# A change to a kernel

A Trainium2 kernel in raw Bass. Each change is traced through the code before it is run; then its result is given, and at the end why.

## The inputs

From the reference program:

~~~python
D_MODEL = 1024
BATCH = 1
SEQ = 512
DEPTH = 2
DEC_BATCH = 8
DEC_SEQ = 4
PAST_LEN = 1024
PAGE_SIZE = 128
DN_HEADS = 4
DN_DK = 128
DN_DV = 128
DN_CONV = 4
DN_CHUNK = 64
SW_QHEADS = 8
SW_KVHEADS = 2
SW_HD = 64
SW_GROUP = SW_QHEADS // SW_KVHEADS
WINDOW = 128
DN_QK_W = DN_HEADS * DN_DK
DN_V_W = DN_HEADS * DN_DV
CONV_DIM = 2 * DN_QK_W + DN_V_W
SW_Q_W = SW_QHEADS * SW_HD
SW_KV_W = SW_KVHEADS * SW_HD
MIX_W = DN_V_W + SW_Q_W
OFF_Z = CONV_DIM
OFF_B = OFF_Z + DN_V_W
OFF_A = OFF_B + DN_HEADS
OFF_SQ = OFF_A + DN_HEADS
OFF_SK = OFF_SQ + SW_Q_W
OFF_SV = OFF_SK + SW_KV_W
IN_DIM = OFF_SV + SW_KV_W
PK_HEADS = 8
N_KEYS = 128
N_EXPERTS = N_KEYS * N_KEYS
PK_QDIM = 256
PK_HALF = PK_QDIM // 2
PK_TOPK = 16
PEER_BLOCK = 128
EPS = 1e-6
kernel_name = 'hymba_deltanet_swa_sink_peer_adaln_step'
_drawn_inputs = setup_inputs
def setup_inputs(seed: int = 0) -> dict:
    key = jax.random.key(seed)
    ks = jax.random.split(key, 26)
    f32 = jnp.float32
    def nrm(k, shape, scale):
        return jax.random.normal(k, shape, f32) * scale
    n_buf = min(WINDOW, PAST_LEN)
    dt = jnp.exp(jax.random.uniform(ks[20], (DEPTH, DN_HEADS), f32, math.log(1e-3), math.log(1e-1)))
    return {
        'x_prompt': nrm(ks[0], (BATCH, SEQ, D_MODEL), 1.0),
        'x_sample': nrm(ks[1], (DEC_BATCH, DEC_SEQ, D_MODEL), 1.0),
        'state_delta': nrm(ks[2], (DEPTH, DEC_BATCH, DN_HEADS, DN_DK, DN_DV), 0.05),
        'state_conv': nrm(ks[3], (DEPTH, DEC_BATCH, DN_CONV - 1, CONV_DIM), 1.0),
        'cache_swa_k': nrm(ks[4], (DEPTH, DEC_BATCH, n_buf, SW_KVHEADS, SW_HD), 1.0),
        'cache_swa_v': nrm(ks[5], (DEPTH, DEC_BATCH, n_buf, SW_KVHEADS, SW_HD), 1.0),
        'c_prompt': nrm(ks[6], (BATCH, D_MODEL), 1.0),
        'c_sample': nrm(ks[7], (DEC_BATCH, D_MODEL), 1.0),
        'norm1_g': 1.0 + nrm(ks[8], (DEPTH, D_MODEL), 0.02),
        'norm2_g': 1.0 + nrm(ks[9], (DEPTH, D_MODEL), 0.02),
        'final_norm_g': 1.0 + nrm(ks[10], (D_MODEL,), 0.02),
        'w_ada': nrm(ks[11], (DEPTH, D_MODEL, 6 * D_MODEL), 0.5 * D_MODEL ** -0.5),
        'b_ada': nrm(ks[12], (DEPTH, 6 * D_MODEL), 0.01),
        'w_in': nrm(ks[13], (DEPTH, D_MODEL, IN_DIM), D_MODEL ** -0.5),
        'conv_w': nrm(ks[14], (DEPTH, DN_CONV, CONV_DIM), DN_CONV ** -0.5),
        'dn_a_log': jnp.log(jax.random.uniform(ks[15], (DEPTH, DN_HEADS), f32, 1.0, 16.0)),
        'dn_dt_bias': dt + jnp.log(-jnp.expm1(-dt)),
        'dn_norm_g': 1.0 + nrm(ks[16], (DEPTH, DN_DV), 0.02),
        'sw_sinks': nrm(ks[17], (DEPTH, SW_QHEADS), 0.5),
        'w_out': nrm(ks[18], (DEPTH, MIX_W, D_MODEL), MIX_W ** -0.5),
        'peer_wq': nrm(ks[19], (DEPTH, D_MODEL, PK_HEADS * PK_QDIM), D_MODEL ** -0.5),
        'peer_keys': nrm(ks[21], (DEPTH, PK_HEADS, 2, N_KEYS, PK_HALF), PK_HALF ** -0.5),
        'peer_u': nrm(ks[22], (DEPTH, N_EXPERTS, D_MODEL), D_MODEL ** -0.5),
        'peer_v': nrm(ks[23], (DEPTH, N_EXPERTS, D_MODEL), 0.5),
    }
def setup_inputs(seed=0):
    import zlib
    import numpy as np
    out = dict(_drawn_inputs(seed))
    spreads = {}
    factors = {'norm2_g': 3.242,
     'final_norm_g': 2.912,
     'b_ada': 2.787,
     'dn_norm_g': 6.074,
     'sw_sinks': 8.0}
    for name, (base, spread) in spreads.items():
        noise = np.random.default_rng([zlib.crc32(name.encode()), seed]).standard_normal(out[name].shape)
        drawn = base * np.exp(spread * noise) if base else spread * noise
        out[name] = __import__('jax').numpy.asarray(drawn.astype(out[name].dtype))
    for name, factor in factors.items():
        out[name] = (out[name] * factor).astype(out[name].dtype)
    return out
~~~

## The kernel

This version passes the check below. Parts that the changes do not touch are left out, as marked.

~~~python
from contextlib import ExitStack
import concourse.bass as bass
from concourse import mybir
F32 = mybir.dt.float32
U32 = mybir.dt.uint32
ALU = mybir.AluOpType
ACT = mybir.ActivationFunctionType
AX = mybir.AxisListType.X
P = 128
L = 2
D = 1024
KC = D // P
TILES = 4
UNITS = TILES + 1
NB, SLOTS = 8, 16
HIST = 3
H = 4
CH = 12
QH, HD = 8, 64
NKEY = 128
PKH = 8
TOPK = 16
NEXP = NKEY * NKEY
EXPERTS = PKH * TOPK
EPS = 1e-6
MISC = 264
LEVELS = 7
G = 2
R = 4
LAG = 2
PG = EXPERTS // G
SG = PG // 4
LG = TILES * PG + SG
CHUNKS = ["mod_a", "conv0", "conv1", "conv2", "swq", "z", "misc", "state", "cache",
          "wo0", "wo1", "mod_b", "wq0", "wq1", "wq2", "wq3", "keys"]
BIG = {"conv0": 0, "conv1": 1, "conv2": 2, "swq": 3, "z": 4, "wo0": 5, "wo1": 6,
       "wq0": 7, "wq1": 8, "wq2": 9, "wq3": 10}
PER_UNIT = dict(
# ... lines 39 to 46 left out
AHEAD = dict(x_mid=16, x_stored=16, idx_taken=1, x_out=1, keys_ps=1, wq_ps=1)
SEAMS = dict(norm1=1, conv0=1, conv1=1, conv2=1, swq=1, z=2, misc=2, qkv=2, qk=2, decay=2, kk=2,
             **{f"{at}{i}": 1 for i in range(LEVELS) for at in ("half", "level")},
             rhs=2, state=2, scores=3, softmax=3, pv=2, wo=2, norm2=2, wq0=1, wq1=1, wq2=1, wq3=1,
             keys=2, top0=2, top1=2, top2=1, top3=2, top4=2, top5=2)
assert sum(SEAMS.values()) == PG
DVE_STEPS = {"prompt": 61, "batch": 63}
ACT_STEPS = {"prompt": 1, "batch": 2}
def trunk(nc, ins, outs):
    with ExitStack() as ctx:
        def sb(name, shape, dt=F32):
            return ctx.enter_context(nc.sbuf_tensor(name, shape, dt))
        def ps(name, shape):
            return ctx.enter_context(nc.psum_tensor(name, shape, F32))
        def sem(name):
            return ctx.enter_context(nc.semaphore(name))
        W = sb("W", [P, 2, 4096])
        ubuf = sb("ubuf", [P, R, G, D])
        vbuf = sb("vbuf", [P, R, G, D])
        x = sb("x", [P, D])
        h = sb("h", [P, D])
        hz = sb("hz", [P, 2 * NB * 144])
        h2 = hz[:, 0:D]
        Z = hz[:, :].rearrange("p (i z) -> p i z", i=2)
# ... lines 71 to 74 left out
        qkv = sb("qkv", [P, CH, P])
        decay = sb("decay", [P, H, P])
        X, XT, AT = (uT[:, 4 * i:4 * i + 4, HIST:HIST + P] for i in range(3))
        BT = sb("BT", [P, H, P])
        U1 = sb("U1", [P, H, P])
        QK = sb("QK", [P, H, P])
        S = sb("S", [P, H, P])
# ... lines 82 to 86 left out
        J = sb("J", [P, 2, 2048])
# ... lines 88 to 110 left out
        lcon = sb("lcon", [P, 4 + 4 + 8 + P + 1])
# ... lines 112 to 114 left out
        level = [masks[:, (4 + i) * P:(5 + i) * P] for i in range(LEVELS)]
# ... lines 116 to 120 left out
        def sm(n):
            at_[0] += n
            return small[:, at_[0] - n:at_[0]]
# ... lines 124 to 128 left out
        B = [ps(f"B{i}", [P, 512]) for i in range(6)]
        ACC = [ps(f"ACC{i}", [P, 512]) for i in range(2)]
# ... lines 131 to 133 left out
        layer_in, reset, p_stored = sem("layer_in"), sem("reset"), sem("p_stored")
# ... lines 135 to 141 left out
        bounce_out, bounce_in, cache_out = sem("bounce_out"), sem("bounce_in"), sem("cache_out")
        x0_in = sem("x0_in")
        dve_order, act_order, pool_order, settled = sem("dve_order"), sem("act_order"), sem("pool_order"), sem("settled")
        u_in = [sem(f"u_in{i}") for i in range(R)]
        v_in = [sem(f"v_in{i}") for i in range(R)]
        dots, gelu_sb, ag_sb, diag_sb, v_acc = sem("dots"), sem("gelu_sb"), sem("ag_sb"), sem("diag_sb"), sem("v_acc")
        c_in, wa_in, ba_in = sem("c_in"), [sem("wa_in0"), sem("wa_in1")], sem("ba_in")
        c_silu, mod_ps, mod_sum, mod_sb, mod_out = sem("c_silu"), sem("mod_ps"), sem("mod_sum"), sem("mod_sb"), sem("mod_out")
        V, A, T = nc.vector, nc.scalar, nc.tensor
        def spread(ap, n):
            return ap.unsqueeze(2).to_broadcast([P, ap.shape[1], n])
        def again(ap, n):
            return ap.unsqueeze(1).to_broadcast([P, n, ap.shape[1]])
        def wslot(chunk):
            return W[:, CHUNKS.index(chunk) % 2, :]
        def blocks(chunk):
            return wslot(chunk).rearrange("p (j k n) -> p j k n", j=4, k=KC)
        def cols(chunk):
            return wslot(chunk).rearrange("p (k n) -> p k n", k=KC)
        misc_w = wslot("misc")[:, 0:KC * MISC].rearrange("p (k n) -> p k n", k=KC)
        keys_w = wslot("keys")[:, 0:2048].rearrange("p (j n) -> p j n", j=16)
        SS = wslot("state").rearrange("p (b h d) -> p b h d", b=NB, h=H)
# ... lines 164 to 171 left out
        PT = J[:, 1, :].rearrange("p (j n) -> p j n", j=16)
        qpT = PT
        ET = U1
        RHS = BT
        fin = W[:, :, :].rearrange("p i (r d) -> p (i r) d", d=D)
        h3 = lambda ap: ap.rearrange("p (h n) -> p h n", h=H)
        arena = ubuf[:, :, :, :].rearrange("p a g d -> p (a g d)")
        mod9 = arena[0:9, 0:6 * D]
        bada9 = vbuf[0:9, :, :, :].rearrange("p a g d -> p (a g d)")[:, 0:6 * D]
        ng9 = hz[0:9, 0:D]
        ng9b = hz[0:9, D:2 * D]
        cT = small[:, 128:128 + 72]
        block = ctx.enter_context(nc.Block())
        def steps(eng, dense, peer, before=None, after=None):
            def both(kind, layer, tile, peer_kind=None):
                groups = peer(peer_kind, layer, tile - 1, layer * UNITS + tile - 1) if peer_kind else iter(())
                seams = []
                for seam in dense(kind, layer, tile, layer * UNITS + tile):
                    seams.append(seam)
                    for _ in range(SEAMS[seam]):
                        next(groups, None)
                assert seams == list(SEAMS), seams
                for _ in groups:
                    pass
            with eng.Fori(0, L) as layer:
                if before:
                    before(layer)
                both("prompt", layer, 0)
                with eng.Fori(1, TILES) as tile:
                    both("prompt", layer, tile, "prompt")
                if after:
                    after(layer)
                both("batch", layer, TILES, "prompt")
                for _ in peer("batch", layer, TILES, layer * UNITS + TILES):
                    pass
        def waiter(eng, u):
            def wait(name, n):
                eng.wait_ge(s[name], u * PER_UNIT[name] + AHEAD.get(name, 0) + n)
            return wait
        @block.sync
        def _(sp):
            def settle():
                sp.sem_inc(settled, 1)
            sp.dma_start(outs["xbuf"][0], ins["xs"]).then_inc(x0_in, 16)
            sp.dma_start(cT, ins["cT"]).then_inc(c_in, 16)
            sp.dma_start(ident[:], ins["ident"]).then_inc(const_in, 16)
            sp.dma_start(iota[:], ins["iota"]).then_inc(const_in, 16)
            sp.dma_start(sel[:], ins["sel"]).then_inc(sel_in, 16)
            for l in range(L):
                if l:
                    sp.wait_ge(mod_out, 16 * l)
                    settle()
                sp.dma_start(bada9, ins["b_ada"][l].partition_broadcast(9)).then_inc(ba_in, 16)
                sp.dma_start(ng9, ins["g1n"][l].partition_broadcast(9)).then_inc(ba_in, 16)
                sp.dma_start(ng9b, ins["g2n"][l].partition_broadcast(9)).then_inc(ba_in, 16)
                for j in range(12):
                    n = 12 * l + j
                    if n >= 2:
                        sp.wait_ge(mod_ps, n - 1)
                    sp.dma_start(W[:, n % 2, :], ins["w_ada"][l, j]).then_inc(wa_in[n % 2], 16)
                sp.wait_ge(mod_sb, l + 1)
                sp.dma_start(outs["mod"][l], mod9).then_inc(mod_out, 16)
            sp.wait_ge(mod_out, 16 * L)
            sp.wait_ge(x0_in, 16)
            def layer_start(layer):
                sp.wait_ge(s["x_stored"], 16 + 16 * UNITS * layer)
                settle()
                sp.dma_start(lcon[:], ins["lcon"][layer]).then_inc(layer_in, 16)
                sp.dma_start(cw[:], ins["cw"][layer]).then_inc(layer_in, 16)
            def prompt_end(layer):
                last = waiter(sp, layer * UNITS + TILES - 1)
                last("x_mid", 16)
                settle()
                last("tail_kept", 1)
                settle()
                last("kv_kept", 1)
                settle()
                sp.dma_start(outs["delta_p"][layer], S[:]).then_inc(p_stored, 16)
                sp.dma_start(outs["conv_p"][layer], uT[:, :, 0:HIST]).then_inc(p_stored, 16)
                sp.dma_start(outs["kv_p"][layer], kvtok[:, 0, :]).then_inc(p_stored, 16)
                sp.dma_start(hist, ins["hist"][layer]).then_inc(hist_in, 16)
            def dense(kind, layer, tile, u):
                wait = waiter(sp, u)
                batch = kind == "batch"
                wait("x_mid", 0)
                settle()
                sp.dma_start(x[:], outs["xbuf"][layer, tile]).then_inc(s["x_in"], 16)
                sp.dma_start(masks[:], ins["masks"][tile]).then_inc(s["masks_in"], 16)
                freed = dict(mod_a=("h_normed", 1), conv0=("conv_ps", 1), conv1=("conv_ps", 2),
                             conv2=("conv_ps", 3), swq=("swq_ps", 1), z=("z_ps", 1),
                             misc=("misc_ps", 1), wo0=("wo_ps", 1), wo1=("wo_ps", 2),
                             mod_b=("h2_sb", 1), wq0=("wq_ps", 1), wq1=("wq_ps", 2),
                             wq2=("wq_ps", 3), cache=("pv_ps", 1), before0=("keys_ps", 0), before1=("wq_ps", 0))
                last = ["before0", "before1"]
                seams = iter(SEAMS)
                for c in CHUNKS:
                    i = CHUNKS.index(c) % 2
                    if c == "conv1":
                        yield next(seams)
                    if c in ("state", "cache") and not batch:
                        continue
                    if last[i] == "state":
                        sp.wait_ge(s_stored, 16 * (layer + 1))
                    else:
                        wait(*freed[last[i]])
                    settle()
                    if last[i] == "mod_b":
                        sp.dma_start(outs["xbuf"][layer + 1, tile], x[:]).then_inc(s["x_mid"], 16)
                    last[i] = c
                    if c in BIG:
# ... lines 282 to 290 left out
                    else:
# ... lines 292 to 294 left out
                        src = mod_rows(layer, batch, rows[0] * D, n)
                    sp.dma_start(dst, src).then_inc(w_in[c], 16)
                    if c == "state":
                        sp.wait_ge(tails_sb, layer + 1)
                        settle()
                        sp.dma_start(outs["conv_s"][layer], tails).then_inc(tails_stored, 16)
                    if c == "cache":
                        sp.wait_ge(sup_sb, 4 * (layer + 1))
                        settle()
                        sp.dma_start(outs["delta_s"][layer], SS).then_inc(s_stored, 16)
                if batch:
                    for n, cache in enumerate(("k", "v")):
                        sp.dma_start(outs[cache + "_s"][layer, :, 0:P - 4, :],
                                     ins["cache_" + cache][layer, :, 4:P, :]).then_inc(cache_out, 16)
                        for b in range(NB):
                            lo = SLOTS * b + HIST
                            sp.dma_start(outs[cache + "_s"][layer, b, P - 4:P, :],
                                         kvtok[lo:lo + 4, 1, n * P:(n + 1) * P]).then_inc(cache_out, 16)
                    wait("topk_sb", 1)
                    settle()
                    sp.dma_start(outs["b_idx"], idx[:]).then_inc(bounce_out, 16)
                    sp.dma_start(outs["b_gate"], gate[:]).then_inc(bounce_out, 16)
                    sp.dma_start(outs["b_h2"], h2).then_inc(bounce_out, 16)
                    sp.wait_ge(bounce_out, 48 * (layer + 1))
                    settle()
                    EQ = EXPERTS // 4
                    for q in range(4):
                        for b in range(NB):
                            lo = 32 * q + 4 * b
                            r = slice(SLOTS * b + HIST, SLOTS * b + HIST + 4)
                            sp.dma_start(idx[lo:lo + 4, 0:EQ], outs["b_idx"][r, EQ * q:EQ * q + EQ]).then_inc(bounce_in, 16)
                            sp.dma_start(gate[lo:lo + 4, 0:EQ], outs["b_gate"][r, EQ * q:EQ * q + EQ]).then_inc(bounce_in, 16)
                            sp.dma_start(h2[lo:lo + 4, :], outs["b_h2"][r, :]).then_inc(bounce_in, 16)
                yield from seams
            def peer(kind, layer, tile, u):
                wait = waiter(sp, u)
                wait("x_stored", 0)
                settle()
                wait("x_mid", 16)
                settle()
                sp.dma_start(xp[:], outs["xbuf"][layer + 1, tile]).then_inc(s["xp_in"], 16)
                sp.dma_start(g2p[:], mod_rows(layer, kind == "batch", 5 * D, D)).then_inc(s["xp_in"], 16)
                yield
            def mod_rows(layer, batch, lo, n):
                m = outs["mod"][layer, :, lo:lo + n]
                if batch:
                    return m[1:9].unsqueeze(1).to_broadcast([NB, SLOTS, n])
                return m[0].partition_broadcast(P)
            steps(sp, dense, peer, layer_start, prompt_end)
            sp.wait_ge(s["x_stored"], 16 + 16 * L * UNITS)
            for tile in range(UNITS):
                sp.dma_start(fin[:, tile, :], outs["xbuf"][L, tile]).then_inc(fin_in, 16)
            sp.dma_start(fin[:, UNITS, :], ins["gfin"].partition_broadcast(P)).then_inc(fin_in, 16)
            for tile in range(UNITS):
                sp.wait_ge(fin_out, tile + 1)
                sp.dma_start(outs["y"][tile], fin[:, tile, :]).then_inc(fin_stored, 16)
            sp.wait_ge(fin_stored, 16 * UNITS)
            sp.wait_ge(s["x_stored"], 16 + 16 * L * UNITS)
            sp.wait_ge(p_stored, 48 + 48 * L)
            sp.wait_ge(s_stored, 16 * L)
# ... lines 355 to 358 left out
        def _(pool):
            g = nc.gpsimd
            g.memset(zeros[:], 0.0)
            g.memset(ones[:], 1.0).then_inc(cst, 1)
            pool.wait_ge(cst, 1)
            def settle():
                pool.sem_inc(settled, 1)
            def layer_start(layer):
                pool.wait_ge(p_stored, 48 + 48 * layer)
                pool.wait_ge(s["x_stored"], 16 + 16 * UNITS * layer)
                settle()
                g.tensor_copy(uT[:, :, 0:HIST], zeros[:, 0:CH * HIST].rearrange("p (c t) -> p c t", c=CH))
                g.tensor_copy(kcat[:, 0, :], zeros[:])
                g.tensor_copy(kvtok[:, 0, 0:P], zeros[:])
                g.tensor_copy(kvtok[:, 0, P:2 * P], zeros[:])
                for hh in range(H):
                    last = g.tensor_copy(S[:, hh, :], zeros[:])
                last.then_inc(reset, 1)
            def dense(kind, layer, tile, u):
                yield from SEAMS
            def peer(kind, layer, tile, u):
                wait = waiter(pool, u)
                batch = kind == "batch"
                if batch:
                    pool.wait_ge(bounce_in, 16 * 96 * (layer + 1))
                else:
                    wait("topk_sb", 1)
                settle()
                g.tensor_copy(idxp[:], idx[:]).then_inc(s["idx_taken"], 1)
                wait("idx_taken", 1)
                settle()
                groups = SG if batch else PG
                first = layer * LG + tile * PG
                with pool.Fori(0, groups // R) as i:
                    for par in range(R):
                        n = first + i * R + par
                        pool.wait_ge(dots, n + 1)
                        settle()
                        now = idxp[:, bass.ds(i * (R * G) + par * G, G)]
                        g.tensor_copy(idxu[:, par, :], now).then_inc(pool_order, 1)
                        pool.wait_ge(pool_order, n * 2 + 1)
                        settle()
                        for j in range(G):
                            off = bass.IndirectOffsetOnAxis(ap=idxu[:, par, j:j + 1], axis=0)
                            g.indirect_dma_start(out=ubuf[:, par, j, :], out_offset=None, in_=ins["peer_u"],
                                                 in_offset=off).then_inc(u_in[par], 16)
                        pool.wait_ge(v_acc, n + 1)
                        settle()
                        g.tensor_copy(idxv[:, par, :], now).then_inc(pool_order, 1)
                        pool.wait_ge(pool_order, n * 2 + 2)
                        settle()
                        for j in range(G):
                            off = bass.IndirectOffsetOnAxis(ap=idxv[:, par, j:j + 1], axis=0)
                            g.indirect_dma_start(out=vbuf[:, par, j, :], out_offset=None, in_=ins["peer_v"],
                                                 in_offset=off).then_inc(v_in[par], 16)
                yield
            steps(pool, dense, peer, layer_start)
        @block.scalar
        def _(act):
            state = {"base": 0, "n": 0}
            def link(instruction):
                state["n"] += 1
                instruction.then_inc(act_order, 1)
                act.wait_ge(act_order, state["base"] + state["n"])
            act.wait_ge(c_in, 16)
            A.activation(cT, cT, ACT.Silu).then_inc(c_silu, 1)
            def four(bank):
                return bank[:].rearrange("p (j n) -> p j n", j=4)
            def dense(kind, layer, tile, u):
                wait = waiter(act, u)
                batch = kind == "batch"
                a, b = ACT_STEPS["prompt"], ACT_STEPS["batch"]
# ... lines 431 to 433 left out
                def root(nth, ap):
                    wait("square_sb", nth)
                    A.activation(ap, ap, ACT.Sqrt).then_inc(s["root_sb"], 1)
                def expand(src):
                    n = nx[0]
                    if n >= 2:
                        act.wait_ge(z_used, 20 * layer + n - 1)
                    A.copy(Zd[n % 2], src.rearrange("p (b t) -> p b t", b=NB)).then_inc(z_made, 1)
                    nx[0] += 1
                def channels(i):
                    wait("conv_ps", i + 1)
                    return A.copy(uT[:, 4 * i:4 * i + 4, HIST:HIST + P], four(B[2 + i]))
# ... lines 446 to 564 left out
                assert state["n"] == ACT_STEPS[kind], ("ACT", kind, state["n"])
            def peer(kind, layer, tile, u):
                batch = kind == "batch"
                first = layer * LG + tile * PG
                pick = sel if batch else ident
                def diagonals(k):
                    act.wait_ge(ag_sb, first + k + 1)
                    act.wait_ge(v_acc, first + k + 1)
                    for j in range(G):
                        last = A.activation(diag[:, k % R, j, :], pick[:], ACT.Copy, scale=a4[:, k % R, 2, j:j + 1])
                    last.then_inc(diag_sb, 1)
                groups = SG if batch else PG
                for k in range(groups):
                    if k:
                        diagonals(k - 1)
                    act.wait_ge(dots, first + k + 1 + R)
                    A.activation(a4[:, k % R, 1, :], a4[:, k % R, 0, :], ACT.Gelu).then_inc(gelu_sb, 1)
                    yield
                diagonals(groups - 1)
                waiter(act, u)("x_out", 1)
                act.sem_inc(settled, 1)
                act.dma_start(outs["xbuf"][layer + 1, tile], xp[:]).then_inc(s["x_stored"], 16)
            act.wait_ge(const_in, 32)
            act.wait_ge(sel_in, 16)
            steps(act, dense, peer)
            for tile in range(UNITS):
                act.wait_ge(fin_sq, tile + 1)
                A.activation(ss, ss, ACT.Sqrt).then_inc(fin_root, 1)
        @block.vector
        def _(dve):
            state = {"base": 0, "n": 0}
            def link(instruction):
                state["n"] += 1
                instruction.then_inc(dve_order, 1)
                dve.wait_ge(dve_order, state["base"] + state["n"])
            def settle():
                dve.sem_inc(settled, 1)
            dve.sem_inc(dots, R)
            dve.sem_inc(v_acc, R)
            for name, n in AHEAD.items():
                dve.sem_inc(s[name], n)
            dve.sem_inc(p_stored, 48)
            dve.sem_inc(tails_stored, 16)
            dve.sem_inc(cache_out, 16 * 18)
            for l in range(L):
                dve.wait_ge(ba_in, 48 * (l + 1))
                for j in range(12):
                    dve.wait_ge(mod_ps, 12 * l + j + 1)
                    last = V.tensor_tensor(mod9[:, 512 * j:512 * j + 512], B[j % 2][0:9, :],
                                           bada9[:, 512 * j:512 * j + 512], ALU.add)
                    if j < 11:
                        last.then_inc(mod_sum, 1)
                last.then_inc(mod_sum, 1)
                dve.wait_ge(mod_sum, 12 * (l + 1))
                m = mod9
                V.scalar_tensor_tensor(m[:, D:2 * D], m[:, D:2 * D], 1.0, ng9, ALU.add, ALU.mult)
                V.scalar_tensor_tensor(m[:, 4 * D:5 * D], m[:, 4 * D:5 * D], 1.0, ng9b, ALU.add, ALU.mult).then_inc(mod_sb, 1)
            def norm(wait, nth, src, out, gain, shift):
                link(V.tensor_tensor_reduce(out, src, src, 1.0, 0.0, ALU.mult, ALU.add, ss))
                V.tensor_scalar(ss, ss, 1.0 / D, EPS, ALU.mult, ALU.add).then_inc(s["square_sb"], 1)
                wait("root_sb", nth)
                link(V.reciprocal(rs, ss))
                last = V.scalar_tensor_tensor(out, src, rs, gain, ALU.mult, ALU.mult)
                if shift is not None:
                    link(last)
                    last = V.tensor_tensor(out, out, shift, ALU.add)
                return last
            def dense(kind, layer, tile, u):
                wait = waiter(dve, u)
                batch = kind == "batch"
                a, b = DVE_STEPS["prompt"], DVE_STEPS["batch"]
# ... lines 636 to 642 left out
                if batch:
                    V.memset(hz[:], 0.0).then_inc(z_clear, 1)
                yield "conv1"
                yield "conv2"
# ... lines 647 to 848 left out
                V.tensor_tensor(g3, g3, spread(rn, TOPK), ALU.mult).then_inc(s["topk_sb"], 1)
                assert state["n"] == DVE_STEPS[kind], ("DVE", kind, state["n"])
                yield "top5"
            def peer(kind, layer, tile, u):
                wait = waiter(dve, u)
                batch = kind == "batch"
                first = layer * LG + tile * PG
                rounds = layer * (LG // R) + tile * (PG // R)
                if batch:
                    dve.wait_ge(bounce_in, 16 * 96 * (layer + 1))
                wait("topk_sb", 1)
                wait("x_out", 0)
                V.tensor_copy(h2p[:], h2)
                V.tensor_copy(gatep[:], gate[:]).then_inc(peer_order, 1)
                dve.wait_ge(peer_order, 2 * u + 1)
                def gated(k):
                    dve.wait_ge(gelu_sb, first + k + 1)
                    V.tensor_tensor(a4[:, k % R, 2, :], a4[:, k % R, 1, :], gatep[:, G * k:G * k + G],
                                    ALU.mult).then_inc(ag_sb, 1)
                groups = SG if batch else PG
                for k in range(groups):
                    if k:
                        gated(k - 1)
                    dve.wait_ge(u_in[k % R], (rounds + k // R + 1) * (16 * G))
                    for j in range(G):
                        last = V.tensor_tensor_reduce(ubuf[:, k % R, j, :], ubuf[:, k % R, j, :], h2p[:], 1.0, 0.0,
                                                      ALU.mult, ALU.add, a4[:, k % R, 0, j:j + 1])
                    last.then_inc(dots, 1)
                    yield
                gated(groups - 1)
                wait("acc_ps", 1)
                wait("xp_in", 32)
                for i in range(2):
                    last = V.tensor_tensor(h2p[:, 512 * i:512 * i + 512], ACC[i][:], g2p[:, 512 * i:512 * i + 512], ALU.mult)
                last.then_inc(peer_order, 1)
                dve.wait_ge(peer_order, 2 * u + 2)
                V.tensor_tensor(xp[:], xp[:], h2p[:], ALU.add).then_inc(s["x_out"], 1)
            dve.wait_ge(const_in, 32)
            steps(dve, dense, peer)
            dve.wait_ge(fin_in, 16 * (UNITS + 1))
            for tile in range(UNITS):
                def chain(instruction):
                    instruction.then_inc(fin_order, 1)
                    dve.wait_ge(fin_order, chain.n + 1)
                    chain.n += 1
# ... lines 894 to 899 left out
                chain(V.scalar_tensor_tensor(row, row, rs, fin[:, UNITS, :], ALU.mult, ALU.mult))
                dve.sem_inc(fin_out, 1)
        @block.tensor
        def _(pe):
            pe.wait_ge(c_silu, 1)
            cT3 = cT.rearrange("p (k c) -> p k c", k=KC)
            for n in range(12 * L):
                pe.wait_ge(wa_in[n % 2], 16 * (n // 2 + 1))
                if n >= 2:
                    pe.wait_ge(mod_sum, n - 1)
                w = W[:, n % 2, :].rearrange("p (k n) -> p k n", k=KC)
                for k in range(KC):
                    last = T.matmul(B[n % 2][0:9, :], cT3[:, k, :], w[:, k, :], start=(k == 0), stop=(k == KC - 1))
                last.then_inc(mod_ps, 1)
            def turn(src, banks, name, wait_for):
                for i, bank in enumerate(banks):
                    wait_for(i)
                    for j in range(4):
                        last = T.transpose(bank[:, P * j:P * j + P], src(4 * i + j), ident[:])
                    last.then_inc(s[name], 1)
            def dense(kind, layer, tile, u):
                wait = waiter(pe, u)
                batch = kind == "batch"
                nz = [0]
                none = lambda i: None
                def chunk(c):
                    n = layer + 1 if c in ("state", "cache") else u + 1
                    pe.wait_ge(w_in[c], 16 * n)
                def expanded(out, rhs, start, stop, done=True):
                    n = nz[0]
                    pe.wait_ge(z_made, 20 * layer + n + 1)
                    for b in range(NB):
                        last = T.matmul(out, Zm[n % 2][:, b, :], rhs(b), start=start and b == 0, stop=stop and b == NB - 1)
                    last.then_inc(z_used, 1)
                    nz[0] += 1
# ... lines 935 to 1098 left out
                for c in ("keys", "top0", "top1", "top2", "top3", "top4", "top5"):
                    yield c
            def peer(kind, layer, tile, u):
                wait = waiter(pe, u)
                batch = kind == "batch"
                first = layer * LG + tile * PG
                rounds = layer * (LG // R) + tile * (PG // R)
                any_rhs = ident[:].unsqueeze(1).to_broadcast([P, 4, P])
                def add(k):
                    pe.wait_ge(diag_sb, first + k + 1)
                    pe.wait_ge(v_in[k % R], (rounds + k // R + 1) * (16 * G))
                    for j in range(G):
                        for c in range(2):
                            last = T.matmul(ACC[c][:], diag[:, k % R, j, :], vbuf[:, k % R, j, 512 * c:512 * c + 512],
                                            start=False, stop=False, skip_group_check=True)
                    last.then_inc(v_acc, 1)
                wait("x_out", 0)
                for i in range(2):
                    T.matmul(ACC[i][:], zeros[:], any_rhs, start=True, stop=False, skip_group_check=True)
                groups = SG if batch else PG
                for k in range(groups):
                    if k >= LAG:
                        add(k - LAG)
                    yield
                for k in range(groups - LAG, groups):
                    add(k)
                for i in range(2):
                    last = T.matmul(ACC[i][:], zeros[:], any_rhs, start=False, stop=True, skip_group_check=True)
                last.then_inc(s["acc_ps"], 1)
            pe.wait_ge(const_in, 32)
            pe.wait_ge(cst, 1)
            steps(pe, dense, peer)
def constants():
    import numpy as np
    r, c = np.arange(P)[:, None], np.arange(P)[None, :]
    same = r // SLOTS == c // SLOTS
    tok = lambda n: (n % SLOTS >= HIST) & (n % SLOTS < HIST + 4)
    masks = []
    for tile in range(UNITS):
        batch = tile == TILES
        if batch:
            causal, strict = same & (c >= r), same & (c > r)
            prev, cur = tok(r) & (c > r % SLOTS - HIST), same & tok(r) & tok(c) & (c <= r)
            valid = tok(r)
        else:
            causal, strict = c >= r, c > r
            prev, cur = (c > r) & (tile > 0), c <= r
            valid = r >= 0
        levels = [(r // (2 * b) == c // (2 * b)) & (c % (2 * b) >= b) & (r % (2 * b) < b)
                  for b in (1 << i for i in range(LEVELS))]
        rows = r // SLOTS == np.arange(NB)[None, :]
        swm = np.where(np.concatenate([prev, cur], 1), 0.0, -1e30)
        masks.append(np.concatenate([causal, strict, swm, *levels, valid, rows], 1).astype(np.float32))
    sel = np.zeros((P, P), np.float32)
    for p in range(P):
        b, t = p % 32 // 4, p % 4
        sel[p, SLOTS * b + HIST + t] = 1
    return {"masks": np.stack(masks), "sel": sel, "ident": np.eye(P, dtype=np.float32),
            "iota": np.tile(np.arange(TOPK, dtype=np.float32), (P, 1))}
def layout(i):
# ... lines 1159 to 1161 left out
    QW, VW = H * P, H * P
    CONV = 2 * QW + VW
# ... lines 1164 to 1170 left out
    def blocked(m):
        return m.reshape(L, KC, P, 4, P).transpose(0, 2, 3, 1, 4).reshape(L, P, 4096)
    def columns(m):
        return m.reshape(L, KC, P, -1).transpose(0, 2, 1, 3).reshape(L, P, -1)
# ... lines 1175 to 1180 left out
    rows = lambda v: np.broadcast_to(v[:, None, :], (L, P, v.shape[1]))
    off = np.broadcast_to((np.arange(L) * NEXP).astype(np.float32)[:, None, None], (L, P, 1))
    lcon = np.concatenate([rows(a["dn_a_log"]), rows(a["dn_dt_bias"]), rows(a["sw_sinks"]), rows(a["dn_norm_g"]), off], 2)
# ... lines 1184 to 1200 left out
OUTS = {
# ... lines 1202 to 1204 left out
SCRATCH = {"xbuf": ((L + 1, UNITS, P, D), F32), "mod": ((L, 9, 6 * D), F32), "b_idx": ((P, EXPERTS), U32),
           "b_gate": ((P, EXPERTS), F32), "b_h2": ((P, D), F32)}
def kernel(**inputs):
# ... lines 1208 to 1212 left out
    ins = {k: nc.dram_tensor("in_" + k, v.shape, mybir.dt.from_np(v.dtype), kind="ExternalInput").ap() for k, v in arrays.items()}
    outs = {k: nc.dram_tensor("out_" + k, shape, F32, kind="ExternalOutput").ap() for k, shape in OUTS.items()}
    outs |= {k: nc.dram_tensor("dram_" + k, shape, dt).ap() for k, (shape, dt) in SCRATCH.items()}
# ... lines 1216 to 1232 left out
~~~

## The check

Each version is built for the chip and then run in the instruction-level simulator with its race detector on. The run must end, and the outputs must be finite and agree with the reference within bounds. A version can fail by a data race, a semaphore race, a deadlock, NaN or inf, wrong values, a read of memory that it has not written, or a refusal by the build. The simulator fills memory that was never written with NaN and refuses most reads of bytes that still belong to an earlier tile.

## Change 1, to the kernel above

~~~diff
--- before.py
+++ after.py
@@ -50,6 +50,12 @@
              rhs=2, state=2, scores=3, softmax=3, pv=2, wo=2, norm2=2, wq0=1, wq1=1, wq2=1, wq3=1,
              keys=2, top0=2, top1=2, top2=1, top3=2, top4=2, top5=2)
 assert sum(SEAMS.values()) == PG
+BATCH_SEAMS = {f"{at}{i}": 1 for i in range(LEVELS) for at in ("half", "level")} | dict(rhs=1, state=1)
+assert sum(BATCH_SEAMS.values()) == SG
+MB = 12
+MOD_SEAMS = dict(qkv=1, qk=1, decay=1, kk=1, state=1, scores=1, softmax=1,
+                 top0=1, top1=1, top2=1, top3=1, top4=1)
+assert sum(MOD_SEAMS.values()) == MB
 DVE_STEPS = {"prompt": 61, "batch": 63}
 ACT_STEPS = {"prompt": 1, "batch": 2}
 def trunk(nc, ins, outs):
@@ -145,8 +151,10 @@
         u_in = [sem(f"u_in{i}") for i in range(R)]
         v_in = [sem(f"v_in{i}") for i in range(R)]
         dots, gelu_sb, ag_sb, diag_sb, v_acc = sem("dots"), sem("gelu_sb"), sem("ag_sb"), sem("diag_sb"), sem("v_acc")
-        c_in, wa_in, ba_in = sem("c_in"), [sem("wa_in0"), sem("wa_in1")], sem("ba_in")
-        c_silu, mod_ps, mod_sum, mod_sb, mod_out = sem("c_silu"), sem("mod_ps"), sem("mod_sum"), sem("mod_sb"), sem("mod_out")
+        c_in, wa_in = sem("c_in"), [sem(f"wa_in{i}") for i in range(3)]
+        ba_in = [sem(f"ba_in{i}") for i in range(4)]
+        c_silu, mod_ps, mod_sum, mod_sb = sem("c_silu"), sem("mod_ps"), sem("mod_sum"), sem("mod_sb")
+        mod_out = [sem(f"mod_out{i}") for i in range(2)]
         V, A, T = nc.vector, nc.scalar, nc.tensor
         def spread(ap, n):
             return ap.unsqueeze(2).to_broadcast([P, ap.shape[1], n])
@@ -175,35 +183,45 @@
         RHS = BT
         fin = W[:, :, :].rearrange("p i (r d) -> p (i r) d", d=D)
         h3 = lambda ap: ap.rearrange("p (h n) -> p h n", h=H)
-        arena = ubuf[:, :, :, :].rearrange("p a g d -> p (a g d)")
-        mod9 = arena[0:9, 0:6 * D]
-        bada9 = vbuf[0:9, :, :, :].rearrange("p a g d -> p (a g d)")[:, 0:6 * D]
-        ng9 = hz[0:9, 0:D]
-        ng9b = hz[0:9, D:2 * D]
+        ada = [b[:, 2 * i:2 * i + 2].rearrange("p a g d -> p (a g d)") for b, i in ((ubuf, 0), (ubuf, 1), (vbuf, 0))]
+        edge = vbuf[0:9, 2:4].rearrange("p a g d -> p (a g d)").rearrange("p (i r n) -> p i r n", i=2, r=4)
+        modrow = [edge[:, 0, i, :] for i in range(4)]
+        modgain = [edge[:, 1, i, :] for i in range(4)]
+        GAINS = {2: ("g1n", 0), 3: ("g1n", 1), 8: ("g2n", 0), 9: ("g2n", 1)}
         cT = small[:, 128:128 + 72]
         block = ctx.enter_context(nc.Block())
-        def steps(eng, dense, peer, before=None, after=None):
-            def both(kind, layer, tile, peer_kind=None):
-                groups = peer(peer_kind, layer, tile - 1, layer * UNITS + tile - 1) if peer_kind else iter(())
+        def steps(eng, dense, peer, before=None, after=None, modulation=None):
+            def both(kind, layer, tile, other, table):
                 seams = []
                 for seam in dense(kind, layer, tile, layer * UNITS + tile):
                     seams.append(seam)
-                    for _ in range(SEAMS[seam]):
-                        next(groups, None)
+                    for _ in range(table.get(seam, 0)):
+                        next(other, None)
                 assert seams == list(SEAMS), seams
-                for _ in groups:
+                for _ in other:
                     pass
-            with eng.Fori(0, L) as layer:
-                if before:
-                    before(layer)
-                both("prompt", layer, 0)
+            def groups(kind, layer, tile):
+                return peer(kind, layer, tile, layer * UNITS + tile)
+            def units(layer):
                 with eng.Fori(1, TILES) as tile:
-                    both("prompt", layer, tile, "prompt")
+                    both("prompt", layer, tile, groups("prompt", layer, tile - 1), SEAMS)
                 if after:
                     after(layer)
-                both("batch", layer, TILES, "prompt")
-                for _ in peer("batch", layer, TILES, layer * UNITS + TILES):
-                    pass
+                both("batch", layer, TILES, groups("prompt", layer, TILES - 1), SEAMS)
+            rows = modulation or (lambda l: iter(()))
+            for _ in rows(0):
+                pass
+            if before:
+                before(0)
+            both("prompt", 0, 0, rows(1), MOD_SEAMS)
+            with eng.Fori(0, L - 1) as layer:
+                units(layer)
+                if before:
+                    before(layer + 1)
+                both("prompt", layer + 1, 0, groups("batch", layer, TILES), BATCH_SEAMS)
+            units(L - 1)
+            for _ in groups("batch", L - 1, TILES):
+                pass
         def waiter(eng, u):
             def wait(name, n):
                 eng.wait_ge(s[name], u * PER_UNIT[name] + AHEAD.get(name, 0) + n)
@@ -217,25 +235,16 @@
             sp.dma_start(ident[:], ins["ident"]).then_inc(const_in, 16)
             sp.dma_start(iota[:], ins["iota"]).then_inc(const_in, 16)
             sp.dma_start(sel[:], ins["sel"]).then_inc(sel_in, 16)
-            for l in range(L):
-                if l:
-                    sp.wait_ge(mod_out, 16 * l)
-                    settle()
-                sp.dma_start(bada9, ins["b_ada"][l].partition_broadcast(9)).then_inc(ba_in, 16)
-                sp.dma_start(ng9, ins["g1n"][l].partition_broadcast(9)).then_inc(ba_in, 16)
-                sp.dma_start(ng9b, ins["g2n"][l].partition_broadcast(9)).then_inc(ba_in, 16)
-                for j in range(12):
-                    n = 12 * l + j
-                    if n >= 2:
-                        sp.wait_ge(mod_ps, n - 1)
-                    sp.dma_start(W[:, n % 2, :], ins["w_ada"][l, j]).then_inc(wa_in[n % 2], 16)
-                sp.wait_ge(mod_sb, l + 1)
-                sp.dma_start(outs["mod"][l], mod9).then_inc(mod_out, 16)
-            sp.wait_ge(mod_out, 16 * L)
             sp.wait_ge(x0_in, 16)
             def layer_start(layer):
-                sp.wait_ge(s["x_stored"], 16 + 16 * UNITS * layer)
-                settle()
+                for even_odd in mod_out:
+                    sp.wait_ge(even_odd, 8 * MB * (layer + 1))
+                    settle()
+                if not isinstance(layer, int):
+                    sp.wait_ge(s["topk_sb"], UNITS * layer)
+                    settle()
+                    sp.wait_ge(s["x_stored"], 16 * UNITS * layer)
+                    settle()
                 sp.dma_start(lcon[:], ins["lcon"][layer]).then_inc(layer_in, 16)
                 sp.dma_start(cw[:], ins["cw"][layer]).then_inc(layer_in, 16)
             def prompt_end(layer):
@@ -267,7 +276,10 @@
                 for c in CHUNKS:
                     i = CHUNKS.index(c) % 2
                     if c == "conv1":
-                        yield next(seams)
+                        for seam in seams:
+                            yield seam
+                            if seam == "half0":
+                                break
                     if c in ("state", "cache") and not batch:
                         continue
                     if last[i] == "state":
@@ -310,6 +322,10 @@
                             lo = SLOTS * b + HIST
                             sp.dma_start(outs[cache + "_s"][layer, b, P - 4:P, :],
                                          kvtok[lo:lo + 4, 1, n * P:(n + 1) * P]).then_inc(cache_out, 16)
+                yield from seams
+            def peer(kind, layer, tile, u):
+                wait = waiter(sp, u)
+                if kind == "batch":
                     wait("topk_sb", 1)
                     settle()
                     sp.dma_start(outs["b_idx"], idx[:]).then_inc(bounce_out, 16)
@@ -325,9 +341,6 @@
                             sp.dma_start(idx[lo:lo + 4, 0:EQ], outs["b_idx"][r, EQ * q:EQ * q + EQ]).then_inc(bounce_in, 16)
                             sp.dma_start(gate[lo:lo + 4, 0:EQ], outs["b_gate"][r, EQ * q:EQ * q + EQ]).then_inc(bounce_in, 16)
                             sp.dma_start(h2[lo:lo + 4, :], outs["b_h2"][r, :]).then_inc(bounce_in, 16)
-                yield from seams
-            def peer(kind, layer, tile, u):
-                wait = waiter(sp, u)
                 wait("x_stored", 0)
                 settle()
                 wait("x_mid", 16)
@@ -365,7 +378,8 @@
                 pool.sem_inc(settled, 1)
             def layer_start(layer):
                 pool.wait_ge(p_stored, 48 + 48 * layer)
-                pool.wait_ge(s["x_stored"], 16 + 16 * UNITS * layer)
+                if not isinstance(layer, int):
+                    pool.wait_ge(s["kv_kept"], UNITS * layer)
                 settle()
                 g.tensor_copy(uT[:, :, 0:HIST], zeros[:, 0:CH * HIST].rearrange("p (c t) -> p c t", c=CH))
                 g.tensor_copy(kcat[:, 0, :], zeros[:])
@@ -376,6 +390,10 @@
                 last.then_inc(reset, 1)
             def dense(kind, layer, tile, u):
                 yield from SEAMS
+            def modulation(l):
+                for even_odd in mod_out:
+                    pool.wait_ge(even_odd, 8 * MB * (l + 1))
+                yield
             def peer(kind, layer, tile, u):
                 wait = waiter(pool, u)
                 batch = kind == "batch"
@@ -412,7 +430,7 @@
                             g.indirect_dma_start(out=vbuf[:, par, j, :], out_offset=None, in_=ins["peer_v"],
                                                  in_offset=off).then_inc(v_in[par], 16)
                 yield
-            steps(pool, dense, peer, layer_start)
+            steps(pool, dense, peer, layer_start, modulation=modulation)
         @block.scalar
         def _(act):
             state = {"base": 0, "n": 0}
@@ -584,9 +602,34 @@
                 waiter(act, u)("x_out", 1)
                 act.sem_inc(settled, 1)
                 act.dma_start(outs["xbuf"][layer + 1, tile], xp[:]).then_inc(s["x_stored"], 16)
+            def modulation(l):
+                def load(j):
+                    n = MB * l + j
+                    act.dma_start(ada[n % 3], ins["w_ada"][l, j]).then_inc(wa_in[n % 3], 16)
+                    act.dma_start(modrow[n % 4], ins["b_ada"][l, 512 * j:512 * j + 512].partition_broadcast(9)).then_inc(ba_in[n % 4], 16)
+                    src, part = GAINS.get(j, ("g1n", 0))
+                    act.dma_start(modgain[n % 4], ins[src][l, 512 * part:512 * part + 512].partition_broadcast(9)).then_inc(ba_in[n % 4], 16)
+                def store(j):
+                    act.wait_ge(mod_sb, MB * l + j + 1)
+                    act.dma_start(outs["mod"][l, :, 512 * j:512 * j + 512], modrow[(MB * l + j) % 4]).then_inc(mod_out[j % 2], 16)
+                if l:
+                    for even_odd in mod_out:
+                        act.wait_ge(even_odd, 8 * MB * l)
+                for j in range(3):
+                    load(j)
+                for j in range(MB):
+                    if j:
+                        store(j - 1)
+                    if j and j + 2 < MB:
+                        act.wait_ge(mod_ps, MB * l + j)
+                        if j >= 2:
+                            act.wait_ge(mod_out[j % 2], 8 * MB * l + 16 * (j // 2))
+                        load(j + 2)
+                    yield
+                store(MB - 1)
             act.wait_ge(const_in, 32)
             act.wait_ge(sel_in, 16)
-            steps(act, dense, peer)
+            steps(act, dense, peer, modulation=modulation)
             for tile in range(UNITS):
                 act.wait_ge(fin_sq, tile + 1)
                 A.activation(ss, ss, ACT.Sqrt).then_inc(fin_root, 1)
@@ -606,19 +649,19 @@
             dve.sem_inc(p_stored, 48)
             dve.sem_inc(tails_stored, 16)
             dve.sem_inc(cache_out, 16 * 18)
-            for l in range(L):
-                dve.wait_ge(ba_in, 48 * (l + 1))
-                for j in range(12):
-                    dve.wait_ge(mod_ps, 12 * l + j + 1)
-                    last = V.tensor_tensor(mod9[:, 512 * j:512 * j + 512], B[j % 2][0:9, :],
-                                           bada9[:, 512 * j:512 * j + 512], ALU.add)
-                    if j < 11:
+            def modulation(l):
+                for j in range(MB):
+                    n = MB * l + j
+                    row = modrow[n % 4]
+                    dve.wait_ge(ba_in[n % 4], 32 * (n // 4 + 1))
+                    dve.wait_ge(mod_ps, n + 1)
+                    last = V.tensor_tensor(row, ACC[n % 2][0:9, :], row, ALU.add)
+                    if j in GAINS:
                         last.then_inc(mod_sum, 1)
-                last.then_inc(mod_sum, 1)
-                dve.wait_ge(mod_sum, 12 * (l + 1))
-                m = mod9
-                V.scalar_tensor_tensor(m[:, D:2 * D], m[:, D:2 * D], 1.0, ng9, ALU.add, ALU.mult)
-                V.scalar_tensor_tensor(m[:, 4 * D:5 * D], m[:, 4 * D:5 * D], 1.0, ng9b, ALU.add, ALU.mult).then_inc(mod_sb, 1)
+                        dve.wait_ge(mod_sum, len(GAINS) * l + list(GAINS).index(j) + 1)
+                        last = V.scalar_tensor_tensor(row, row, 1.0, modgain[n % 4], ALU.add, ALU.mult)
+                    last.then_inc(mod_sb, 1)
+                    yield
             def norm(wait, nth, src, out, gain, shift):
                 link(V.tensor_tensor_reduce(out, src, src, 1.0, 0.0, ALU.mult, ALU.add, ss))
                 V.tensor_scalar(ss, ss, 1.0 / D, EPS, ALU.mult, ALU.add).then_inc(s["square_sb"], 1)
@@ -884,7 +927,7 @@
                 dve.wait_ge(peer_order, 2 * u + 2)
                 V.tensor_tensor(xp[:], xp[:], h2p[:], ALU.add).then_inc(s["x_out"], 1)
             dve.wait_ge(const_in, 32)
-            steps(dve, dense, peer)
+            steps(dve, dense, peer, modulation=modulation)
             dve.wait_ge(fin_in, 16 * (UNITS + 1))
             for tile in range(UNITS):
                 def chain(instruction):
@@ -903,14 +946,17 @@
         def _(pe):
             pe.wait_ge(c_silu, 1)
             cT3 = cT.rearrange("p (k c) -> p k c", k=KC)
-            for n in range(12 * L):
-                pe.wait_ge(wa_in[n % 2], 16 * (n // 2 + 1))
-                if n >= 2:
-                    pe.wait_ge(mod_sum, n - 1)
-                w = W[:, n % 2, :].rearrange("p (k n) -> p k n", k=KC)
-                for k in range(KC):
-                    last = T.matmul(B[n % 2][0:9, :], cT3[:, k, :], w[:, k, :], start=(k == 0), stop=(k == KC - 1))
-                last.then_inc(mod_ps, 1)
+            def modulation(l):
+                for n in range(MB * l, MB * l + MB):
+                    pe.wait_ge(wa_in[n % 3], 16 * (n // 3 + 1))
+                    if n >= 2:
+                        pe.wait_ge(mod_sb, n - 1)
+                    w = ada[n % 3].rearrange("p (k n) -> p k n", k=KC)
+                    for k in range(KC):
+                        last = T.matmul(ACC[n % 2][0:9, :], cT3[:, k, :], w[:, k, :], start=(k == 0), stop=(k == KC - 1))
+                    last.then_inc(mod_ps, 1)
+                    yield
+                pe.wait_ge(mod_sb, MB * (l + 1))
             def turn(src, banks, name, wait_for):
                 for i, bank in enumerate(banks):
                     wait_for(i)
@@ -1127,7 +1173,7 @@
                 last.then_inc(s["acc_ps"], 1)
             pe.wait_ge(const_in, 32)
             pe.wait_ge(cst, 1)
-            steps(pe, dense, peer)
+            steps(pe, dense, peer, modulation=modulation)
 def constants():
     import numpy as np
     r, c = np.arange(P)[:, None], np.arange(P)[None, :]
~~~

### Trace

1. The diff, hunk by hunk.
- Constants: `BATCH_SEAMS` (16 seams, `SG` = 16), `MB` = 12, `MOD_SEAMS` (12 seams).
- Semaphores: three `wa_in`, four `ba_in`, two `mod_out`.
- Views: `ada` over `ubuf[:, 0:2]`, `ubuf[:, 2:4]`, `vbuf[:, 0:2]`; `modrow`, `modgain` over `vbuf[0:9, 2:4]`.
- `steps`: layer 1 modulation rides on unit 0; the batch peer of layer 0 (u = 4) rides on unit 5.
- SP: modulation loop removed, with its `mod_out`, `mod_ps`, `mod_sb` waits; new waits in `layer_start`; seams yielded up to `half0`; the bounce moves into `peer`.
- Pool: `kv_kept` replaces `x_stored`; `modulation` waits on `mod_out`.
- ACT: loads and stores of the modulation.
- DVE: per-block add from `ACC[n % 2]`, gain multiply.
- PE: matmuls from `ada[n % 3]` into `ACC[n % 2]`.

2. Shapes and engines. Each `ada` is 2 × 2 × 1024 = 4096 floats, the size of the old `W` slot. `edge` is 4096 = 2 × 4 × 512 and is disjoint from `ada[2]`. The new DMAs are plain fp32 copies from ACT, a queue that the Trainium skill, DMA: Bandwidth & Descriptors, lists as HWDGE. The DVE add has one PSUM input; `row` and `modgain` both start at partition 0. Blocks 2, 3 cover columns 1024 to 2048 and blocks 8, 9 cover 4096 to 5120, the old `m[:, D:2 * D]` and `m[:, 4 * D:5 * D]`.

3. Can `load(j + 2)` overwrite weights that PE still reads? The slot is (j + 2) % 3 = (j − 1) % 3. At l = 0, j = 1, `load(3)` targets `ada[0]` behind `act.wait_ge(mod_ps, MB * l + j)` = 1, the increment of block 0. At j = 5 `load(7)` targets `ada[1]` behind 5 (block 4). At j = 9 `load(11)` targets `ada[2]` behind 9 (block 8). PE waits 16, 16, 16, 32 for n = 0 to 3 and 128 on `wa_in[2]` for n = 23. One DMA is in flight per `wa_in`.

4. Can `modrow` be refilled while its store is reading? At j = 2 `load(4)` targets `modrow[0]`, and `mod_out[0]` ≥ 16 is `store(0)`. At j = 9 `load(11)` targets `modrow[3]`, and `mod_out[1]` ≥ 64 is stores 1, 3, 5, 7. The same skill page warns that two DMAs in flight on one semaphore can fill each other's count. `store(j)` is issued only in trip j + 1, after the wait of trip j, so no later store can supply it. Stores 8 and 10 do overlap on `mod_out[0]`, but the next wait is the full 6 × 16 = 96 = `8 * MB`. `modgain` is read before `mod_sb` rises, and `store(j - 1)` waits for `mod_sb` ≥ j ahead of the load. `ba_in` gets two DMAs per fill, and DVE waits for both: 32, 64, up to 192 at n = 23.

5. PSUM. PE rewrites `ACC[n % 2]` behind `pe.wait_ge(mod_sb, n - 1)`, raised after the DVE read of block n − 2. Block n + 1 is written in the other bank while DVE reads block n. Unit 0 has no peer, so nothing printed shares `ACC` there. The first peer matmul follows `pe.wait_ge(mod_sb, MB * (l + 1))` = 24, which `for _ in other` runs after the last seam. It has `start=True` over all 128 partitions, so the nine-row groups leave no stale bits. The `mod_sum` waits run 1 to 4, then 5 to 8, and order the add before the gain multiply on DVE.

6. Do the first gathers land on `ada` or `edge` too early? `dots` and `v_acc` start at 4, so they hold nothing back. Pool runs `rows(1)` at seam `qkv` of unit 0 and waits for both `mod_out` ≥ 192. Those stores followed `mod_sb` = 24, which followed `mod_ps` = 24. All modulation reads of `ubuf` and `vbuf` are therefore finished before the first `indirect_dma_start`. Layer 1 loads reuse the buffers behind `act.wait_ge(even_odd, 8 * MB * l)` = 96.

7. `outs["mod"]` is read by SP after `layer_start`, which waits 96 for layer 0 and 192 for layer 1, the full counts.

8. The weaker `x_stored` wait. For layer 1 it is 80 = 16 ahead + 4 stores, units 0 to 3, which covers `xbuf[1, 0]`. The batch tile `xbuf[1, 4]` is stored at the end of unit 5 and read by unit 9. In between, the SP peer for u = 5 runs `wait("x_stored", 0)` = 5 × 16 + 16 = 96, the fifth store. `lcon` and `cw` are reloaded behind `topk_sb` ≥ 5, the last printed increment of the batch dense on DVE.

9. The moved bounce. In unit 5 SP loads `mod_a` and `conv0`, reaches `half0`, and runs the peer for u = 4 before `conv1`. Its waits are `topk_sb` = 5, `bounce_out` = 48, `x_stored` = 80 and `x_mid` = 96; all come from units up to 4 or from SP's own DMAs, so none needs `conv1`. DVE copies `h2` and `gate` at its `half0` behind `bounce_in` ≥ 1536, then waits on `peer_order` ≥ 9, well before `norm2` and `top5`. The printed `V.memset(hz[:], 0.0)` is under `if batch`. Whether a prompt unit touches `hz`, `idx` or `gate` before `half0` lies in the parts of `dense` left out.

10. Does the batch peer stall on its tail? Sixteen seams give k = 0 to 15; `gated(15)`, `diagonals(15)`, `add(14)` and `add(15)` run after the dense. Pool's last trip, relative n = 15, needs `v_acc` ≥ first + 16; with 4 ahead that is `add(11)`, issued at k = 13. Pool thus ends inside the seams, and the tail chain DVE, ACT, PE, DVE, ACT has no back edge.

11. Modulation inside unit 0. At its seam j, ACT needs `mod_sb` and `mod_ps` of block j − 1, from the previous seam. PE at seam j needs a load from seam j − 2, or from ACT's `qkv` for blocks 0 to 2. DVE at seam j needs PE at seam j. For `top0` to `top4` PE yields after all its dense work, which closes those five. The yield positions for `qkv` to `softmax` are left out.

12. Pool's reset of `uT[:, :, 0:HIST]`, `kcat[:, 0, :]`, `kvtok[:, 0]` and `S` now waits for `p_stored` ≥ 96 and `kv_kept` ≥ 5. `p_stored` covers the three SP reads. The cache DMAs read `kvtok[lo:lo + 4, 1, ...]`, the other slot. The line that raises `kv_kept` in the batch unit is left out.

13. `cT = small[:, 128:128 + 72]` is now read by PE throughout unit 0, while `sm(n)` hands out columns of `small` to the dense code. The size of `small` and the `sm` calls are left out, so an overlap can be neither shown nor excluded.

14. Weighing. Every printed write, read, increment and wait in steps 3 to 10 is ordered with exact counts, and no printed line gives a fault. The riskiest new access that can be traced is Pool's first gather into `ubuf` and `vbuf` over the modulation buffers, closed by `pool.wait_ge(even_odd, 8 * MB * (l + 1))` at 192. The forecast is a pass, with a data race as the likeliest alternative.

Verdict before the run: it passes the check (chance of passing: 60 in 100).

### Result

The version failed with a data race.

~~~text
RaceCondition: Single-core race (core 0)
READ(lcon) without proper synchronization with prior op WRITE(lcon) that updates layer_in to 48, but this READ only waited on layer_in >= 32. The prior op is SDMA packets on HWDGE queue of SP (qSPDynamicHW) engines 0,1,2,3,4,5,6,7,8,9,10,11,12,13,14,15 (#131 on engine 0).
Prior Instruction I-338 :  SP DMACopy out=[dt.float32@lcon_set:[[145, 128], [1, 145]]] in=[dt.float32@in_lcon_set+18560:[[145, 128], [1, 145]]] queue=qSPDynamicHW mode=Copy oob_is_err=True cce_op=AluOpType.bypass single_packet=False ant_dge_precooked=True  update:S[layer_in]+=16
Current Instruction I-7157 : DVE TensorScalarPtr wait:S[dve_order]>=304 out=[dt.float32@pf_set:[[256, 128], [1, 128]]] in=[dt.float32@pf_set:[[256, 128], [1, 128]], dt.float32@lcon_set+144:[[145, 128], [1, 1]]] op0=AluOpType.add reverse0=False op1=AluOpType.bypass reverse1=False apply_transpose=False is_tensor_scalar_addr=False is_scalar_tensor_tensor=False is_tensor_tensor_scan=False negate_second_output=False  update:S[dve_order]++1
~~~

## Trying a fix

The DVE read adds `lcon` column 144, the expert offset; its wait 304 = 4 × 61 + 60 places it late in layer 0's batch unit. It needed `layer_in` 32, but SP's layer 1 write, bringing 48, preceded it. `topk_sb` rises to 5 only after that read, so SP's `topk_sb` wait must be missing. The change guards it by `not isinstance(layer, int)`. `Fori(0, L - 1)` has one trip and likely hands back a plain integer: `layer + 1` is then integer 1 and both SP waits vanish. Step 8 took them as emitted. The guard must exclude only integer 0. Restoring the written waits cures this without moving the reload. Pool's `kv_kept` wait has the same guard and is mended too.

~~~diff
--- before.py
+++ after.py
@@ -241,5 +241,5 @@
                     sp.wait_ge(even_odd, 8 * MB * (layer + 1))
                     settle()
-                if not isinstance(layer, int):
+                if not isinstance(layer, int) or layer > 0:
                     sp.wait_ge(s["topk_sb"], UNITS * layer)
                     settle()
@@ -379,5 +379,5 @@
             def layer_start(layer):
                 pool.wait_ge(p_stored, 48 + 48 * layer)
-                if not isinstance(layer, int):
+                if not isinstance(layer, int) or layer > 0:
                     pool.wait_ge(s["kv_kept"], UNITS * layer)
                 settle()
~~~

For layer 1 SP now waits for `topk_sb` 5 and `x_stored` 80, so the `lcon` write follows the batch unit's reads. Both counts come from units up to 4, whose loads SP has already issued, so no cycle appears. Pool waits for `kv_kept` 5. The risks are the left-out raise of `kv_kept`, whether it covers every use of `S` and `kcat`, and a race in `cT` or the early bounce that this fault hid. A pass is somewhat likelier than not. Chance of passing: 66 in 100.

The patched version passed the check.

The run confirms the cause. For a `layer` that is no integer the new test emits what the old one did, so the pass shows that it was an integer. The patch cures the fault and keeps the change; it was not run on a chip. The cause's "must exclude only integer 0" is too strict: without the guard layer 0 would wait for 0, already met. Pool's hunk, untested alone, is not proven.

## Why change 1 failed

A test on `layer`'s Python type decides at build time whether a wait exists at all. In the earlier kernel the unconditional `x_stored` wait, 96 at layer 1, protected this DMA.

A chip is exposed too: the Trainium skill, Trainium Architecture, says engines synchronize only through semaphores, so DVE could add offset 16384 instead of 0 and pick layer 1's experts.

The trace in hindsight. Step 8's "`lcon` and `cw` are reloaded behind `topk_sb` ≥ 5" is false: it evaluated the wait's value and assumed that the wait is emitted; no step looked at the line above it. The printed code raised the question: the guard depends on the Python type of `layer + 1`, and its only intended non-int caller is `eng.Fori(0, L - 1)`, a one-trip loop at `L = 2`. Tracing the skipped branch leaves in `layer_start` only the `mod_out` waits at 192, met since unit 0, before the `lcon` DMA.

The same slip makes two more statements false for the failing version: the `x_stored` wait of 80 in step 8, and "`kv_kept` ≥ 5" in step 12. `xbuf[1, 0]` stays covered by the SP peer's `wait("x_stored", 0)` = 64 at u = 3. Step 14's "no printed line gives a fault", and its claim that steps 3 to 10 are all ordered, are false for the same reason. It then ranked Pool's first gather as the riskiest access that can be traced; the patched version keeps those lines. The counts in steps 3 to 7 and 9 hold.

To carry over. Where a build-time test, such as `isinstance(layer, int)`, decides whether a semaphore wait is emitted, check every caller, one-trip `Fori` loops included, and trace what orders the accesses behind the wait if the test skips it.
